# A change to a kernel

A Trainium2 kernel in Tile. Each change is traced through the code before it is run; then its result is given, and at the end why.

## The inputs

From the reference program:

~~~python
D_MODEL = 1024
BATCH = 1
SEQ = 256
DEPTH = 2
GRID_W = 64
CTX_LEN = 256
MIX_W = D_MODEL // 2
N_BRANCH = 4
CHUNK = 128
GMLP_GROUPS = 4
GMLP_GD = MIX_W // GMLP_GROUPS
CONV_W = 31
MLSTM_HEADS = 4
MLSTM_DH = MIX_W // MLSTM_HEADS
QK_CONV = 3
POOL_WINDOWS = (2, 4, 8, 16)
POOL_GD = MIX_W // len(POOL_WINDOWS)
D_FF = 128 * ((8 * D_MODEL // 3 + 127) // 128)
ALPHA = (2 * DEPTH) ** 0.25
BETA = (8 * DEPTH) ** -0.25
LN_EPS = 1e-6
FFN_RES = 0.5
OFF_A = 0
OFF_B = OFF_A + 2 * MIX_W
OFF_C = OFF_B + 2 * MIX_W
OFF_C_GATES = OFF_C + 3 * MIX_W
OFF_C_O = OFF_C_GATES + 4 * MLSTM_HEADS
OFF_D = OFF_C_O + MIX_W
OFF_G = OFF_D + MIX_W
IN_COLS = OFF_G + N_BRANCH * D_MODEL
kernel_name = "hybrid_gated_branch_dit_trunk"
~~~

The reference program's inputs, by name, type and shape:

~~~text
x: float32 [1, 256, 1024]
c: float32 [1, 1024]
ctx: float32 [1, 256, 1024]
c_ctx: float32 [1024]
w_ada: float32 [2, 1024, 9216]
b_ada: float32 [2, 9216]
ln_g: float32 [2, 3, 1024]
ln_b: float32 [2, 3, 1024]
ffn_w_in: float32 [2, 2, 1024, 5632]
ffn_w_out: float32 [2, 2, 2816, 1024]
w_in: float32 [2, 1024, 8720]
b_in: float32 [2, 8720]
gmlp_ln_g: float32 [2, 512]
gmlp_ln_b: float32 [2, 512]
gmlp_ws: float32 [2, 4, 128, 128]
gmlp_bs: float32 [2, 4, 128]
conv_w: float32 [2, 31, 512]
conv_b: float32 [2, 512]
conv_ln_g: float32 [2, 512]
conv_ln_b: float32 [2, 512]
qk_conv_w: float32 [2, 3, 1024]
mlstm_ln_g: float32 [2, 512]
pool_w: float32 [2, 4, 128, 128]
pool_scale: float32 [2, 512]
w_branch: float32 [2, 4, 512, 1024]
w_out: float32 [2, 1024, 1024]
~~~

## The kernel

This version passes the check below. Parts that the changes do not touch are left out, as marked.

~~~python
import math
from contextlib import ExitStack
import numpy as np
import concourse.bass as bass
import concourse.tile as tile
from concourse import mybir
from concourse._compat import with_exitstack
F32 = mybir.dt.float32
F32R = mybir.dt.float32r
AF = mybir.ActivationFunctionType
ALU = mybir.AluOpType
PSUM = bass.MemoryType.PSUM
D = 1024
T = 256
# ... lines 15 to 20 left out
WINS = (2, 4, 8, 16)
# ... lines 22 to 24 left out
OFF_O = 3600
OFF_D = 4112
OFF_G = 4624
# ... lines 28 to 34 stand in the diff
                  ("b_q", 4), ("b_k", 4), ("b_o", 4), ("b_d", 4), ("b_g", 32), ("b_li", 1), ("b_f", 1),
                  ("conv_w", 124), ("conv_b", 4), ("conv_ln_g", 4), ("conv_ln_b", 4), ("qk_w", 24),
                  ("mlstm_g", 4), ("pool_s", 4)):
# ... lines 38 to 44 stand in the diff
    nc = tc.nc
    const = ctx.enter_context(tc.tile_pool(name="const", bufs=1))
    wp = ctx.enter_context(tc.tile_pool(name="wp", bufs=3))
    xp = ctx.enter_context(tc.tile_pool(name="xp", bufs=8))
    bp = ctx.enter_context(tc.tile_pool(name="bp", bufs=33))
    sp = ctx.enter_context(tc.tile_pool(name="sp", bufs=4))
    psm = ctx.enter_context(tc.tile_pool(name="psm", bufs=5, space=PSUM))
    psx = ctx.enter_context(tc.tile_pool(name="psx", bufs=3, space=PSUM))
    uid = [0]
    def nm(s):
        uid[0] += 1
        return f"{s}{uid[0]}"
    def blk(s="b", dt=F32, w=512):
        return bp.tile([128, 520], dt, tag="b", name=nm(s))[:, :w]
    def mmb(s="mm"):
        return psm.tile([128, 512], F32, tag="mm", name=nm(s))
    def aux(s="ax"):
        return psx.tile([128, 512], F32, tag="ax", name=nm(s))
# ... lines 63 to 69 stand in the diff
        if scale is None:
            act(hi, src, AF.Copy)
            tt(out=lo, in0=src, in1=hi.bitcast(F32), op=ALU.subtract)
        else:
            act(hi, src, AF.Copy, scale=scale)
            stt(out=lo, in0=src, scalar=scale, in1=hi.bitcast(F32), op0=ALU.mult, op1=ALU.subtract)
    def wload(ap, n=1024):
        raw = wp.tile([128, 1024], F32, tag="raw", name=nm("raw"), bufs=4)
        nc.sync.dma_start(raw[:, :n], ap)
        hi = wp.tile([128, 1024], F32R, tag="hi", name=nm("hi"), bufs=4)
        lo = wp.tile([128, 1024], F32R, tag="lo", name=nm("lo"), bufs=4)
# ... lines 81 to 93 stand in the diff
        V.memset(ones[n], 1.0 / n)
    one_row = const.tile([64, T], F32, name="one_row")
    V.memset(one_row, 1.0)
    eps = const.tile([128, 1], F32, name="eps")
    V.memset(eps, EPS)
    cur = {}
    def load_c():
# ... lines 101 to 105 left out
        cur["c"] = c.rearrange("p (v d) -> p v d", v=2)
        cur["junk"] = sp.tile([128, D], mybir.dt.bfloat16, tag="pd", name=nm("junk"), bufs=6)
# ... lines 108 to 113 stand in the diff
    pos = const.tile([128, 272], F32, name="pos")
    def col(l, name, i=0, n=1):
        o = _COLS[name][0] + i
        return cols[l][:, o:o + n]
    ah = [const.tile([128, 512], F32, name=f"ah{k}") for k in range(8)]
    mod, gp, bpc, gate = {}, {}, {}, {}
    def mods(l, s):
        m = const.tile([128, 2, 24], F32, name=f"mod{l}{s}")
        mod[l, s] = m
        first = (l, s) == (0, 0)
        order = ([] if first else [c * 8 + k for k in range(8) for c in (1, 0)]) + [16 + k for k in range(8)]
        for n, t in enumerate(order):
            w = wp.tile([128, D], F32, tag="raw", name=nm("ada"), bufs=4)
# ... lines 127 to 149 left out
    bg = []
    def pump(n):
        while n > 0 and bg:
            try:
                next(bg[0])
                n -= 1
            except StopIteration:
                bg.pop(0)
    def finish(g):
        for _ in g:
            pass
        if g in bg:
            bg.remove(g)
    def vcols(s):
        return slice(s * T, s * T + T)
    class Norm:
        def __init__(self, n, tiles, pre=False):
            self.n, self.tiles, self.pre, self.bc = n, tiles, pre, {}
        def arrive(self, m, cs):
# ... lines 169 to 175 stand in the diff
                tt(out=d[:, cs], in0=d[:, cs], in1=self.sh[:, cs], op=ALU.subtract)
            if m == 0 and self.pre:
# ... lines 178 to 184 stand in the diff
                self.q = sq
            else:
                if m == 1:
                    self.s = blk("lns")
                tt(out=self.q[:, cs], in0=self.q[:, cs], in1=sq[:, cs], op=ALU.add)
                tt(out=self.s[:, cs], in0=(self.tiles[0] if m == 1 else self.s)[:, cs], in1=d[:, cs], op=ALU.add)
        def finish(self, s):
            H = slice(0, 64)
# ... lines 193 to 217 stand in the diff
    def start(mid):
        xh, xl = xtiles()
        g = const.tile([128, 2, 8], F32, name="gp00")
        b = const.tile([128, 8, 2], F32, name="bp00")
        m = const.tile([128, 2, 8], F32, name="sc00")
        p = aux("shift")
        tiles, rows = [], None
        ws = {}
# ... lines 226 to 232 left out
        for u in range(4):
            wa = []
            for k in (2 * u, 2 * u + 1):
                wa.append(wp.tile([128, D], F32, tag="raw", name=nm("ada"), bufs=4))
                nc.sync.dma_start(wa[-1], I["wada"][0, 8 + k])
            for k in (2 * u, 2 * u + 1):
                nc.sync.dma_start(ah[k], I["xc"][k])
            if u < 3:
                load(u + 1)
            if u % 2 == 0:
# ... lines 243 to 249 stand in the diff
                w = wa[k % 2]
                for v in range(2):
# ... lines 252 to 258 stand in the diff
                pk = (pos[:, 4 * k:4 * k + 4].rearrange("p (r c) -> p r c", c=1) if k < 4 else
                      pos[:, 16 + (k - 4) * 64:80 + (k - 4) * 64].rearrange("p (r c) -> p r c", r=1))
                G_.tensor_tensor(out=x3, in0=x3, in1=pk.to_broadcast([128, 4, 64]), op=ALU.add)
                xf = blk("xf")
# ... lines 263 to 277 left out
        return xh, xl, tiles
    alg = {}
    class Boundary:
# ... lines 281 to 292 stand in the diff
            a = alg[self.ls]
            c = vcols(v)
            if v in self.keep:
                for k in range(8):
                    act(ah[k][:, c], ah[k][:, c], AF.Identity, scale=a[:, 0, k:k + 1], bias=a[:, 1, k:k + 1])
        def later(self, order):
# ... lines 299 to 315 stand in the diff
            w, k = w[k // 4], k % 4
        return w[:, k * 128:k * 128 + 128]
    def mmk(tiles, xh, xl, c):
        n = len(xh)
# ... lines 320 to 357 left out
        tiles = []
# ... lines 359 to 366 left out
        tiles = []
        for h in range(2):
            raw = wp.tile([128, D], F32, tag="raw", name=nm("raw"), bufs=4)
# ... lines 370 to 375 left out
    def ffn(l, w, bd, first, cs, order, np_, nm_=1):
        s = 2 * w
        nrm = Norm(1024, ah, True)
        xh, xl = first[:2] if bd is None else (bd.xh, bd.xl)
        rest = None
        for pi, (j0, j1) in enumerate(PARTS):
            gh, gl = [], []
            j = j0
            while j < j1:
                js = list(range(len(first[2]) // 2 if bd is None else 2)) if j == 0 else [j]
                tiles = first[2] if j == 0 and bd is None else ffn_tiles(l, w, js)
                if j == 0 and bd is not None:
                    head_tiles(tiles, bd, order, cs)
                elif j == 0:
                    mmk(tiles, xh, xl, cs)
                else:
                    for t in tiles:
                        mmk([t], xh, xl, cs)
                for i, jj in enumerate(js):
                    sg = blk("sg")
                    act(sg[:, cs], tiles[2 * i][0][:, cs], AF.Silu)
                    tt(out=sg[:, cs], in0=sg[:, cs], in1=tiles[2 * i + 1][0][:, cs], op=ALU.mult)
                    a, b = blk("gh", F32R), blk("gl", F32R)
                    split(a[:, cs], b[:, cs], sg[:, cs])
                    gh.append(a)
                    gl.append(b)
                    pump(np_)
                j += len(js)
            if pi == 0:
                finish_gate(l, s)
            fin = pi == len(PARTS) - 1
            def evac(m, p, c, vs):
                resid(m, p, l, s, vs)
                if fin:
                    nrm.arrive(m, c)
                pump(nm_)
            rest = out_tiles(lambda m: wload(I["ffn_out"][l, w, m, :, j0 * 128:j1 * 128], (j1 - j0) * 128),
                             gh, gl, cs, order, evac, LAG if fin and len(order) > 1 else 0)
        return nrm, rest
    mgen = {(l, s): mods(l, s) for l in range(DEPTH) for s in range(3)}
    def finish_gate(l, s):
        if (l, s) not in gate:
# ... lines 418 to 450 stand in the diff
            return p
        def tokproj(grp, toks):
            ps = {t: mmb() for t in toks}
            for i in range(4):
                wh, wl = chunk((grp, i))
                for t in toks:
                    for kk in range(2):
                        k = 2 * i + kk
# ... lines 459 to 467 stand in the diff
        def padded(w, s="pd"):
            if 2 * w <= 520:
                return blk(s, F32, 2 * w).rearrange("p (s t) -> p s t", t=w)
            t = sp.tile([128, 2, 286], F32, tag="pd", name=nm(s), bufs=6)
# ... lines 472 to 477 left out
        yd = {}
        def pool_in():
# ... lines 480 to 499 left out
            def run():
                for g in (3, 2, 1, 0):
# ... lines 502 to 519 left out
                    for s in range(nset):
                        tt(out=dv[:, s], in0=dv[:, s], in1=iv, op=ALU.mult)
                    yield
                    tt(out=dv, in0=dv, in1=ph[g][:, :nset, lo:lo + T], op=ALU.subtract)
                    yield
                    dh, dl = blk("dh", F32R), blk("dl", F32R)
                    split(dh[:, cs], dl[:, cs], dst[:, cs])
                    yield
                    p = aux()
                    c = slice(g * 128, g * 128 + 128)
                    mm3(p[:, cs], pwh[:, c], pwl[:, c], dh[:, cs], dl[:, cs], True, True)
                    f = blk("yd")
                    act(f[:, cs], p[:, cs], AF.Copy, scale=col(l, "pool_s", g))
# ... lines 533 to 535 left out
        yb = []
        def conv_in():
# ... lines 538 to 542 left out
            for i in range(4):
# ... lines 544 to 547 left out
                pg = inproj("Bg", i)
                th = blk("th")
                act(th[:, cs], pg[:, cs], AF.Tanh, scale=0.5, bias=hb[:, i:i + 1])
                pb = blk("pb")
# ... lines 552 to 565 stand in the diff
                        for n, _, av in two:
                            stt(out=av, in0=ap_[n][:, :nset, j:j + T], scalar=wv[:, n * 31 + j:n * 31 + j + 1], in1=av,
                                op0=ALU.mult, op1=ALU.add)
                            yield
                    for n, a, _ in two:
                        acc.append(a)
                        nrm.arrive(n, cs)
                        yield
                for v in order_x:
                    nrm.finish(v)
# ... lines 576 to 582 stand in the diff
                    stt(out=acc[i][:, cs], in0=th[:, cs], scalar=1.0, in1=acc[i][:, cs], op0=ALU.add, op1=ALU.mult)
                    yb.append(acc[i])
                    yield
            return run()
        ya = []
        def gmlp_in():
            rows = {n: row(n) for n in ("bgv", "gg", "gb", "bs")}
            ps = tokproj("Av", toks)
            vt = {}
            for t in toks:
# ... lines 593 to 595 left out
                vt[t] = b
            ut = []
            for i in range(4):
                p = inproj("Au", i)
# ... lines 600 to 606 stand in the diff
                mv = sp.tile([128, 4, 2], F32, tag="gmv", name=nm("gmv"), bufs=1)
                for t in toks:
                    st = small(6, "gst")
                    V.bn_stats(st, vt[t])
                    V.bn_aggr(mv[:, t], st)
                    yield
                lo, hi = toks[0], toks[-1] + 1
                rs = sp.tile([128, 4], F32, tag="grs", name=nm("grs"), bufs=1)
# ... lines 615 to 617 left out
                for t in toks:
                    ts(out=vt[t], in0=vt[t], scalar1=mv[:, t, 0:1], scalar2=rs[:, t:t + 1],
                       op0=ALU.subtract, op1=ALU.mult)
                    tt(out=vt[t], in0=vt[t], in1=rows["gg"], op=ALU.mult)
                    tt(out=vt[t], in0=vt[t], in1=rows["gb"], op=ALU.add)
                    yield
                for g in range(4):
# ... lines 625 to 631 stand in the diff
                       in1=rows["bs"][:, c].unsqueeze(1).to_broadcast([128, nb, 128]), op=ALU.add)
                    tt(out=ut[g][:, cs], in0=z[:, cs], in1=ut[g][:, cs], op=ALU.mult)
                    ya.append(ut[g])
                    yield
            return run()
        yc = []
        KSC = (MW // 4) ** -0.5
        R = slice(0, 64)
        dirs = ((0, slice(0, 32)), (1, slice(32, 64)))
        X = {}
        kq = {}
# ... lines 643 to 660 left out
        def gates_v_in():
            raw = wp.tile([128, 1024], F32, tag="raw", name=nm("raw"), bufs=4)
            nc.sync.dma_start(raw[:, :128], I["w_gt"][l])
            hi = wp.tile([128, 1024], F32R, tag="hi", name=nm("hi"), bufs=4)
            lo = wp.tile([128, 1024], F32R, tag="lo", name=nm("lo"), bufs=4)
            G_.memset(hi.bitcast(F32), 0.0)
            G_.memset(lo.bitcast(F32), 0.0)
            h8, l8 = hi.rearrange("p (k c) -> p k c", c=128), lo.rearrange("p (k c) -> p k c", c=128)
            r8 = raw[:, :128].rearrange("p (k c) -> p k c", c=16)
            for i, o in ((0, 0), (1, 64), (2, 32), (3, 96)):
                split(h8[:, :, o:o + 4], l8[:, :, o:o + 4], r8[:, :, 4 * i:4 * i + 4])
            pgt = mmb("gt")
            for k in range(8):
                mm3(pgt, h8[:, k], l8[:, k], xh[k], xl[k], k == 0, k == 7)
            li, f = blk("li"), blk("lf")
            ts(out=li[R], in0=pgt[R], scalar1=col(l, "b_li")[R], scalar2=None, op0=ALU.add)
            V.tensor_copy(f[R], pgt[64:128])
            ts(out=f[R], in0=f[R], scalar1=col(l, "b_f")[R], scalar2=None, op0=ALU.add)
            X["li"], X["f"] = li, f
            vaug = sp.tile([128, 2080], F32, tag="big", name=nm("vaug"), bufs=1).rearrange("p (t h c) -> p t h c", t=4, h=4)
            G_.memset(vaug[:, :, :, 128:130], 1.0)
            X["v"] = vaug
            bv = row("bv")
            ps = tokproj("v", range(4))
            for t in range(4):
                tt(out=vaug[:, t, :, 0:128], in0=b3(ps[t]), in1=b3(bv), op=ALU.add)
            return rows_run()
        def rows_run():
            def view(t, r, s, d):
                x = t[r, s * T:s * T + T]
                return x if d == 0 else x[:, ::-1]
            li, f, e = X["li"], X["f"], blk("e")
            stt(out=e[R], in0=f[R], scalar=-1.0, in1=f[R], op0=ALU.mult, op1=ALU.min)
            act(e[R], e[R], AF.Exp)
            act(e[R], e[R], AF.Ln, bias=1.0)
            stt(out=f[R], in0=f[R], scalar=0.0, in1=e[R], op0=ALU.min, op1=ALU.subtract)
            yield
# ... lines 698 to 720 stand in the diff
            for t in toks:
                nc.tensor.transpose(pcv[:, 0, t], a[R, t * 128:t * 128 + 128], ident[R, R])
                nc.tensor.transpose(pcv[:, 1, t], mt[R, t * 128:t * 128 + 128], ident[R, R])
            pw_ = aux("wcol")
# ... lines 725 to 727 left out
            cb = sp.tile([128, 2, 4, 64], F32, tag="colb", name=nm("colb"), bufs=1)
            tl = slice(toks[0], toks[-1] + 1)
            V.tensor_copy(cb[:, 0, tl], pcv[:, 0, tl])
            ts(out=cb[:, 1, tl], in0=pcv[:, 1, tl], scalar1=-1.0, scalar2=88.0, op0=ALU.mult, op1=ALU.min)
# ... lines 732 to 738 stand in the diff
            conv3("k", h, every, inproj("k", h, every), col(l, "b_k", h))
# ... lines 740 to 746 stand in the diff
                nc.tensor.transpose(pk[:, st * 128:st * 128 + 128], k[:, st * 128:st * 128 + 128], ident)
            kw = blk("kw")
            kwv = kw.rearrange("p (d s k) -> p d s k", d=2, k=128)
            for d in range(2):
                for st in range(2):
                    act(kwv[:, d, st], pk[:, st * 128:st * 128 + 128], AF.Copy, scale=wc[:, st, 32 * d + h:32 * d + h + 1])
            yield
            pC = aux("C")
# ... lines 755 to 761 stand in the diff
            cf = 0.25 * KSC
            for s in sets:
# ... lines 764 to 770 stand in the diff
                qkv = b3(qk)
                Sx = []
                qw = blk("qw") if s == 1 else None
# ... lines 774 to 780 stand in the diff
                    tt(out=mkv, in0=rw, in1=masks[:, d:d + 1].to_broadcast([128, 2, 128]), op=ALU.add)
                    Ev = b3(blk("E")[:, :384])
                    mid = (rw[:, 1], 0) if d == 0 else (rw[:, 0], 1)
                    for i, (src, st) in enumerate(((mkv[:, 0], 0), mid, (mkv[:, 1], 1))):
                        act(Ev[:, i], src, AF.Exp, scale=-1.0, bias=cb[:, 0, 2 * s + st, c:c + 1])
                    yield
                    if d == 0:
                        tt(out=Ev[:, 0:2], in0=Ev[:, 0:2], in1=qkv[:, 0:2], op=ALU.mult)
                        tt(out=Ev[:, 2], in0=Ev[:, 2], in1=qkv[:, 3], op=ALU.mult)
                    else:
                        tt(out=Ev[:, 0], in0=Ev[:, 0], in1=qkv[:, 0], op=ALU.mult)
                        tt(out=Ev[:, 1:3], in0=Ev[:, 1:3], in1=qkv[:, 2:4], op=ALU.mult)
# ... lines 793 to 799 stand in the diff
                    t = 2 * s + ti
                    pn_ = aux("num")
                    pv = pn_[:, :260].rearrange("p (d c) -> p d c", c=130)
                    for d in range(2):
# ... lines 804 to 807 left out
                        ops = [(Sx[d][:, bi], vaug[:, 2 * s + st, h, 0:129]) for bi, st in terms]
# ... lines 809 to 815 stand in the diff
                    tt(out=dn, in0=pv[:, :, 128], in1=dn, op=ALU.max)
                    V.reciprocal(dn, dn)
                    c = slice(h * 128, h * 128 + 128)
# ... lines 819 to 828 stand in the diff
                mv = sp.tile([128, 4, 2], F32, tag="hmv", name=nm("hmv"), bufs=2)
                for h in range(4):
                    st = small(6, "hst")
                    V.bn_stats(st, hs[t][:, h * 128:h * 128 + 128])
                    V.bn_aggr(mv[:, h], st)
                rs = small(4, "hrs")
                ts(out=rs, in0=mv[:, :, 1], scalar1=EPS, scalar2=None, op0=ALU.add)
                act(rs, rs, AF.Sqrt)
                V.reciprocal(rs, rs)
                for h in range(4):
                    c = slice(h * 128, h * 128 + 128)
# ... lines 840 to 860 stand in the diff
                split(a[:, cs], b[:, cs], y[k][:, cs], scale)
                yh.append(a)
                yl.append(b)
            for m2 in range(4):
                bh, bl = chunk(("br", i * 4 + m2))
                for mm_ in range(2):
                    m = 2 * m2 + mm_
                    pg = inproj("G", i * 8 + m)
                    pp = mmb()
                    for k in range(4):
                        c = slice(k * 256 + mm_ * 128, k * 256 + mm_ * 128 + 128)
                        mm3(pp[:, cs], bh[:, c], bl[:, c], yh[k][:, cs], yl[k][:, cs], k == 0, k == 3)
                    th = blk("th")
                    act(th[:, cs], pg[:, cs], AF.Tanh, scale=0.5, bias=hbg[:, i * 8 + m:i * 8 + m + 1])
                    if first:
                        mg.append(blk("mg"))
                        stt(out=mg[m][:, cs], in0=th[:, cs], scalar=1.0, in1=pp[:, cs], op0=ALU.add, op1=ALU.mult)
# ... lines 878 to 914 stand in the diff
            split(a[:, cs], b[:, cs], mg[k][:, cs], 0.5)
            gh.append(a)
            gl.append(b)
        finish_gate(l, 1)
        nrm = Norm(1024, ah, True)
# ... lines 920 to 922 left out
        rest = out_tiles(lambda m: chunk(("o2", m)), gh, gl, cs, order_x, evac, LAG if nset > 1 else 0)
        return nrm, rest
    full, xonly = slice(0, 512), slice(T, 512)
# ... lines 926 to 932 stand in the diff
    nrm, rest = mixer(0, bd, full, (0, 1), order)
# ... lines 934 to 943 stand in the diff
    nrm, rest = mixer(1, bd, xonly, (1,), order)
    bd = Boundary(nrm, 1, 1, 1, 2, (1,), rest)
# ... lines 946 to 956 stand in the diff
    t = np.arange(T)
# ... lines 958 to 965 left out
def _kmaj(w):
    K, n = w.shape
# ... lines 968 to 986 left out
        lo, hi = w // 2, w - 1 - w // 2
# ... lines 988 to 1055 left out
~~~

## The check

Each version is built for the chip and then run in the instruction-level simulator with its race detector on. The run must end, and the outputs must be finite and agree with the reference within bounds. A version can fail by a data race, a semaphore race, a deadlock, NaN or inf, wrong values, a read of memory that it has not written, or a refusal by the build. The simulator fills memory that was never written with NaN and refuses most reads of bytes that still belong to an earlier tile. Tile gives a tile its slot at its first write; tiles of one tag take their slots in the order in which the code first writes them, while other ready work may be reordered; a deadlock over slots is found when the kernel is built.

## Change 1, to the kernel above

~~~diff
--- before.py
+++ after.py
@@ -28,7 +28,10 @@
 PARTS = ((0, 6), (6, 14), (14, 22))
 LAG = 3
 AHEAD = 1
-MID = (1, 2, 3)
+HEAD = 3
+PUMPS = ((3, 2), (3, 2), (3, 0))
+PLAIN = [('G', 24), ('G', 26), ('G', 28), ('G', 30), ('o', 3), ('Ba', 3), ('G', 16), ('o', 0), ('G', 31), ('Au', 1), ('G', 15), ('G', 25), ('G', 22), ('Au', 3)]
+MID = (1, 2)
 _COLS = {}
 _n = 0
 for _name, _c in (("ln_g", 24), ("ln_b", 24), ("b_ada", 72), ("b_u", 4), ("b_a", 4), ("b_gt", 4),
@@ -38,7 +41,11 @@
     _COLS[_name] = (_n, _c)
     _n += _c
 NCOL = _n
-SLICES = ((8, 4, 8, 8, 8, 10), (8, 4, 8, 8, 8, 10))
+ORDER = ('B mD A V mA K O mB mC', 'B mD A V mA K O mB mC')
+LEAD = (0, 0)
+SLOW = 1.1
+CHUNKS = {"A": ("Av", "Au"), "V": ("v",), "O": ("o",)}
+MERGE = {"mA": 0, "mB": 1, "mC": 2, "mD": 3}
 ROWS = ("bv", "bgv", "gg", "gb", "bs")
 @with_exitstack
 def trunk_kernel(ctx: ExitStack, tc: tile.TileContext, I: dict, out: bass.AP):
@@ -63,7 +70,20 @@
     def small(w, s="s"):
         return sp.tile([128, w], F32, tag=f"s{w}", name=nm(s))
     V, S, G_ = nc.vector, nc.scalar, nc.gpsimd
-    tt, ts, stt = V.tensor_tensor, V.tensor_scalar, V.scalar_tensor_tensor
+    work = {"pe": 0.0, "v": 0.0}
+    def size(ap):
+        return math.prod(ap.shape[1:])
+    def counted(f, fix, per):
+        def g(*a, **k):
+            work["v"] += fix + per * size(k["out"] if "out" in k else a[0])
+            return f(*a, **k)
+        return g
+    tt, stt = (counted(f, 70, 1.05) for f in (V.tensor_tensor, V.scalar_tensor_tensor))
+    ts, scan = counted(V.tensor_scalar, 70, 0.55), counted(V.tensor_tensor_scan, 70, 1.05)
+    def mm(o, w, x, **kw):
+        n = size(o)
+        work["pe"] += n * 1.69 if w.dtype == F32 else max(n * 0.42, 108 if n > 128 else 213)
+        nc.tensor.matmul(o, w, x, **kw)
     def act(o, i, f, **kw):
         S.activation(o, i, f, **kw)
     def split(hi, lo, src, scale=None):
@@ -81,13 +101,18 @@
         split(hi[:, :n], lo[:, :n], raw[:, :n])
         return hi, lo
     def mm3(ps, wh, wl, xh, xl, start, stop):
-        nc.tensor.matmul(ps, wh, xh, start=start, stop=False)
-        nc.tensor.matmul(ps, wh, xl, start=False, stop=False)
-        nc.tensor.matmul(ps, wl, xh, start=False, stop=stop)
+        mm(ps, wh, xh, start=start, stop=False)
+        mm(ps, wh, xl, start=False, stop=False)
+        mm(ps, wl, xh, start=False, stop=stop)
     ident = const.tile([128, 128], F32, name="ident")
     masks = const.tile([128, 2, 128], F32, name="masks")
     def sel(r):
         return ident[0:64, r:r + 1].to_broadcast([64, 128])
+    identr = const.tile([64, 64], F32R, name="identr")
+    def spread(o, c, hi, lo):
+        w = identr[:, c:c + 1].to_broadcast([64, 128])
+        mm(o, w, hi, start=True, stop=False)
+        mm(o, w, lo, start=False, stop=True)
     ones = {}
     for n in (512, 1024):
         ones[n] = const.tile([128, 128], F32, name=f"ones{n}")
@@ -108,6 +133,7 @@
     ccol = const.tile([128, 8, 2], F32, name="ccol")
     nc.sync.dma_start(ccol, I["ccol"])
     nc.sync.dma_start(ident, I["ident"])
+    act(identr, ident[0:64, 0:64], AF.Copy)
     act(ccol, ccol, AF.Silu)
     load_c()
     cols = [const.tile([128, NCOL], F32, name=f"cols{l}") for l in range(DEPTH)]
@@ -169,7 +195,7 @@
             d = self.tiles[m]
             if m == 0:
                 p = aux("sh")
-                nc.tensor.matmul(p[:, cs], ones[self.n], d[:, cs], start=True, stop=True)
+                mm(p[:, cs], ones[self.n], d[:, cs], start=True, stop=True)
                 self.sh = blk("sh")
                 act(self.sh[:, cs], p[:, cs], AF.Copy, scale=self.n / 128.0)
             if m == 0 or not self.pre:
@@ -178,7 +204,10 @@
                 for t in self.tiles[1:]:
                     tt(out=t[:, cs], in0=t[:, cs], in1=self.sh[:, cs], op=ALU.subtract)
             sq = blk("sq")
-            act(sq[:, cs], d[:, cs], AF.Square)
+            if m == len(self.tiles) - 1 and self.pre:
+                tt(out=sq[:, cs], in0=d[:, cs], in1=d[:, cs], op=ALU.mult)
+            else:
+                act(sq[:, cs], d[:, cs], AF.Square)
             if m == len(self.tiles) - 2 and self.pre:
                 act(sp.tile([128, 1], F32, tag="dmy", name=nm("dmy"), bufs=1), sq[:, cs.start:cs.start + 1], AF.Sqrt)
             if m == 0:
@@ -193,25 +222,28 @@
             p = aux("st")
             for i, x in enumerate((self.q, self.s)):
                 for q in range(2):
-                    nc.tensor.matmul(p[32 * q:32 * q + 32, i * 128:i * 128 + 128], ones[self.n][:, 0:32],
+                    mm(p[32 * q:32 * q + 32, i * 128:i * 128 + 128], ones[self.n][:, 0:32],
                                      x[:, s * T + q * 128:s * T + q * 128 + 128], start=True, stop=True)
             e2, mu = p[H, 0:128], p[H, 128:256]
+            m = sp.tile([64, 128], F32, tag="lnm", name=nm("lnm"), bufs=2)
             v = sp.tile([64, 128], F32, tag="lnv", name=nm("lnv"), bufs=2)
-            r = sp.tile([64, 2, 128], F32, tag="lnr", name=nm("lnr"), bufs=2)
-            act(v, mu, AF.Square)
+            b, c = aux("bcm"), aux("bcr")
+            act(m, mu, AF.Copy)
+            tt(out=v, in0=m, in1=m, op=ALU.mult)
+            for q in range(2):
+                mm(b[:, q * 128:q * 128 + 128], sel(32 * q), m, start=True, stop=True)
             tt(out=v, in0=e2, in1=v, op=ALU.subtract)
             act(v, v, AF.Sqrt, bias=eps[H])
-            V.reciprocal(r[:, 0], v)
-            tt(out=r[:, 1], in0=mu, in1=r[:, 0], op=ALU.mult)
-            b = aux("bc")
-            bv = b.rearrange("p (j q t) -> p j q t", j=2, q=2)
+            V.reciprocal(v, v)
             for q in range(2):
-                nc.tensor.matmul(bv[:, :, q], sel(32 * q), r, start=True, stop=True)
-            self.bc[s] = b
-        def z(self, m, s, o):
+                mm(c[:, q * 128:q * 128 + 128], sel(32 * q), v, start=True, stop=True)
+            self.bc[s] = b[:, 0:T], c[:, 0:T]
+        def center(self, m, s, o):
             c = vcols(s)
-            tt(out=o[:, c], in0=self.tiles[m][:, c], in1=self.bc[s][:, 0:T], op=ALU.mult)
-            tt(out=o[:, c], in0=o[:, c], in1=self.bc[s][:, T:], op=ALU.subtract)
+            tt(out=o[:, c], in0=self.tiles[m][:, c], in1=self.bc[s][0], op=ALU.subtract)
+        def scale(self, m, s, o):
+            c = vcols(s)
+            tt(out=o[:, c], in0=o[:, c], in1=self.bc[s][1], op=ALU.mult)
     def xtiles():
         return ([xp.tile([128, 512], F32R, tag="xh", name=nm("xh")) for _ in range(8)],
                 [xp.tile([128, 512], F32R, tag="xl", name=nm("xl")) for _ in range(8)])
@@ -243,7 +275,7 @@
                 rows = aux("row")
             r = rows[0:2, (u % 2) * 256:(u % 2) * 256 + 256]
             for i in range(8):
-                nc.tensor.matmul(r, ccol[:, i], ws[u][i // 2][:, (i % 2) * 256:(i % 2) * 256 + 256], start=i == 0, stop=i == 7)
+                mm(r, ccol[:, i], ws[u][i // 2][:, (i % 2) * 256:(i % 2) * 256 + 256], start=i == 0, stop=i == 7)
             rs = blk("row")[0:2, 0:256]
             act(rs, r, AF.Copy)
             for k in (2 * u, 2 * u + 1):
@@ -252,7 +284,7 @@
                     V.tensor_tensor_reduce(out=cur["junk"], in0=w, in1=cur["c"][:, v], scale=1.0, scalar=0.0,
                                            op0=ALU.mult, op1=ALU.add, accum_out=m[:, v, k:k + 1])
                 ts(out=g[:, :, k], in0=m[:, :, k], scalar1=col(0, "b_ada", 8 + k), scalar2=1.0, op0=ALU.add, op1=ALU.add)
-                nc.tensor.matmul(p[:, 2 * k:2 * k + 2], rs[:, (k % 2) * 128:(k % 2) * 128 + 128], ident[0:2, 0:2],
+                mm(p[:, 2 * k:2 * k + 2], rs[:, (k % 2) * 128:(k % 2) * 128 + 128], ident[0:2, 0:2],
                                  start=True, stop=True)
                 act(b[:, k], p[:, 2 * k:2 * k + 2], AF.Identity, bias=col(0, "b_ada", k))
                 x3 = ah[k][:, T:].rearrange("p (r c) -> p r c", c=64)
@@ -281,12 +313,15 @@
         def __init__(self, nrm, l, s, nl, ns_, keep, rest):
             self.nrm, self.ls, self.nx, self.keep, self.rest = nrm, (l, s), (nl, ns_), keep, rest
             self.xh, self.xl = xtiles()
+            self.xf = {}
         def apply(self, v, ks):
             nrm = self.nrm
             c = vcols(v)
             for k in ks:
                 z, xf = ah[k], blk("xf")
-                nrm.z(k, v, z)
+                if v:
+                    self.xf[k] = xf
+                nrm.scale(k, v, z)
                 act(xf[:, c], z[:, c], AF.Identity, scale=gp[self.nx][:, v, k:k + 1], bias=bpc[self.nx][:, v, k:k + 1])
                 split(self.xh[k][:, c], self.xl[k][:, c], xf[:, c])
         def carry(self, v):
@@ -299,17 +334,24 @@
             for v in order:
                 if v not in self.keep:
                     for k in range(8):
+                        self.nrm.center(k, v, ah[k])
                         self.apply(v, range(k, k + 1))
                         yield
         def prep(self, v):
             if v not in self.nrm.bc:
                 self.nrm.finish(v)
-                self.apply(v, range(2))
+                for k in range(HEAD):
+                    self.nrm.center(k, v, ah[k])
+                self.apply(v, range(HEAD))
+                for k in range(HEAD, 8):
+                    self.nrm.center(k, v, ah[k])
                 for w, go in self.rest:
                     go()
                     self.nrm.finish(w)
-                self.apply(v, range(2, 8))
+                self.apply(v, range(HEAD, 8))
             else:
+                for k in range(8):
+                    self.nrm.center(k, v, ah[k])
                 self.apply(v, range(8))
     def ktile(w, k):
         if isinstance(w, list):
@@ -418,33 +460,64 @@
             finish(mgen[l, s])
     def mixer(l, bd, cs, sets, order):
         xh, xl = bd.xh, bd.xl
-        sl = SLICES[l]
+        tasks = []
+        work.update(pe=0.0, v=0.0)
+        def pump():
+            while tasks and work["v"] * SLOW < work["pe"] + LEAD[l]:
+                t = tasks[0]
+                try:
+                    next(t[2])
+                except StopIteration:
+                    tasks.remove(t)
+        def push(name, g):
+            tasks.append((steps.index(name), len(tasks), g))
+            tasks.sort(key=lambda t: t[:2])
+        def finish(name):
+            for t in [t for t in tasks if t[0] <= steps.index(name)]:
+                for _ in t[2]:
+                    pass
+                tasks.remove(t)
         nset = len(sets)
         N = nset * T
         hasctx = 0 in sets
         order_x = [v for v in order if v in sets]
         every = slice(0, 512)
-        plan = [(g, i) for i in range(4) for g in ("Ba", "Bg")]
-        for i, grp in ((3, "Av Au v"), (0, "kq"), (1, "o"), (2, "o2 o2")):
-            for m2 in range(4):
-                plan += [("br", i * 4 + m2), ("G", i * 8 + 2 * m2), ("G", i * 8 + 2 * m2 + 1)]
-            if grp == "kq":
-                plan += [(g, h) for h in range(4) for g in ("k", "q")]
-            elif grp == "o2 o2":
-                plan += [("o2", m) for m in range(8)]
+        steps = ORDER[l].split()
+        plan = []
+        for n in steps:
+            if n in MERGE:
+                i = MERGE[n]
+                for m2 in range(4):
+                    plan += [("br", i * 4 + m2), ("G", i * 8 + 2 * m2), ("G", i * 8 + 2 * m2 + 1)]
+            elif n in CHUNKS:
+                plan += [(g, h) for g in CHUNKS[n] for h in range(4)]
             else:
-                plan += [(g, h) for g in grp.split() for h in range(4)]
+                plan += [(g, h) for h in range(4) for g in {"B": ("Ba", "Bg"), "K": ("k", "q")}[n]]
+        plan += [("o2", m) for m in range(8)]
         ready = {}
         def chunk(key):
             n = plan.index(key)
             for x in plan[n:n + 1 + AHEAD]:
                 if x not in ready:
                     w = I["w_" + x[0]][l]
-                    ready[x] = wload(w[x[1] // 4, x[1] % 4] if x[0] == "br" else w[x[1]])
+                    w = w[x[1] // 4, x[1] % 4] if x[0] == "br" else w[x[1]]
+                    if plain(x):
+                        ready[x] = wp.tile([128, 1024], F32, tag="raw", name=nm("raw"), bufs=4)
+                        nc.sync.dma_start(ready[x], w)
+                    else:
+                        ready[x] = wload(w)
+            pump()
             return ready[key]
+        def plain(key):
+            return not hasctx and key in PLAIN
         def inproj(grp, i, c=cs):
-            wh, wl = chunk((grp, i))
+            w = chunk((grp, i))
             p = mmb()
+            if plain((grp, i)):
+                for k in range(8):
+                    mm(p[:, c], w[:, k * 128:k * 128 + 128], bd.xf[k][:, c], start=k == 0, stop=k == 7)
+                return p
+            wh, wl = w
             for k in range(8):
                 q = slice(k * 128, k * 128 + 128)
                 mm3(p[:, c], wh[:, q], wl[:, q], xh[k][:, c], xl[k][:, c], k == 0, k == 7)
@@ -459,9 +532,9 @@
                         q = slice(kk * 512, kk * 512 + 512)
                         c = slice(t * 128, t * 128 + 128)
                         st, sp_ = k == 0, k == 7
-                        nc.tensor.matmul(ps[t], xh[k][:, c], wh[:, q], start=st, stop=False)
-                        nc.tensor.matmul(ps[t], xl[k][:, c], wh[:, q], start=False, stop=False)
-                        nc.tensor.matmul(ps[t], xh[k][:, c], wl[:, q], start=False, stop=sp_)
+                        mm(ps[t], xh[k][:, c], wh[:, q], start=st, stop=False)
+                        mm(ps[t], xl[k][:, c], wh[:, q], start=False, stop=False)
+                        mm(ps[t], xh[k][:, c], wl[:, q], start=False, stop=sp_)
             return ps
         def v3(ap):
             return ap.rearrange("p (s t) -> p s t", t=T)
@@ -552,14 +625,15 @@
                 act(pb[:, cs], pa[:, cs], AF.Identity, bias=col(l, "b_a", i))
                 stt(out=ap_[i][:, :nset, 15:271], in0=v3(th[:, cs]), scalar=1.0, in1=v3(pb[:, cs]),
                     op0=ALU.add, op1=ALU.mult)
-                pump(sl[5])
+                pump()
+            pre = [blk("cacc") for _ in range(4)]
             def run():
                 acc = []
                 nrm = Norm(512, acc)
                 for i in (0, 2):
                     two = []
                     for n in (i, i + 1):
-                        a = blk("cacc")
+                        a = pre[n]
                         act(v3(a[:, cs]), ap_[n][:, :nset, 0:T], AF.Identity, scale=wv[:, n * 31:n * 31 + 1], bias=col(l, "conv_b", n))
                         two.append((n, a, v3(a[:, cs])))
                     for j in range(1, 31):
@@ -576,7 +650,8 @@
                     yield
                 for i in range(4):
                     for v in order_x:
-                        nrm.z(i, v, acc[i])
+                        nrm.center(i, v, acc[i])
+                        nrm.scale(i, v, acc[i])
                     act(acc[i][:, cs], acc[i][:, cs], AF.Identity, scale=col(l, "conv_ln_g", i), bias=col(l, "conv_ln_b", i))
                     th = blk("th")
                     act(th[:, cs], acc[i][:, cs], AF.Tanh, scale=0.5)
@@ -600,7 +675,7 @@
                 u = blk("gu")
                 act(u[:, cs], p[:, cs], AF.Gelu_apprx_tanh, bias=col(l, "b_u", i))
                 ut.append(u)
-                pump(sl[1])
+                pump()
             ws = blk("ws")
             nc.sync.dma_start(ws, I["gmlp_ws"][l])
             def run():
@@ -625,7 +700,7 @@
                     c = slice(g * 128, g * 128 + 128)
                     p = aux()
                     for t in toks:
-                        nc.tensor.matmul(p[:, t * 128:t * 128 + 128], vt[t][:, c], ws[:, c], start=True, stop=True)
+                        mm(p[:, t * 128:t * 128 + 128], vt[t][:, c], ws[:, c], start=True, stop=True)
                     z = blk("gz")
                     nb = len(toks)
                     tt(out=z[:, cs].rearrange("p (b t) -> p b t", t=128), in0=p[:, cs].rearrange("p (b t) -> p b t", t=128),
@@ -698,23 +773,26 @@
             b, M = blk("bcs"), blk("M")
             for s in range(2):
                 for d, r in dirs:
-                    V.tensor_tensor_scan(view(b, r, s, d), one_row[r], view(f, r, s, d), 0.0, op0=ALU.mult, op1=ALU.add)
+                    scan(view(b, r, s, d), one_row[r], view(f, r, s, d), 0.0, op0=ALU.mult, op1=ALU.add)
             a = li
             tt(out=a[R], in0=li[R], in1=b[R], op=ALU.subtract)
             yield
             m0, mend = small(1, "m0"), small(1, "mend")
             for d, r in dirs:
-                V.tensor_tensor_scan(view(M, r, 0, d), view(a, r, 0, d), view(a, r, 0, d), 0.0, op0=ALU.max, op1=ALU.max)
+                scan(view(M, r, 0, d), view(a, r, 0, d), view(a, r, 0, d), 0.0, op0=ALU.max, op1=ALU.max)
                 x = T - 1 if d == 0 else 0
                 tt(out=m0[r], in0=b[r, x:x + 1], in1=M[r, x:x + 1], op=ALU.add)
                 ts(out=mend[r], in0=M[r, x:x + 1], scalar1=-1.0, scalar2=None, op0=ALU.mult)
-                V.tensor_tensor_scan(view(M, r, 1, d), view(a, r, 1, d), view(a, r, 1, d), m0[r], op0=ALU.max, op1=ALU.max)
+                scan(view(M, r, 1, d), view(a, r, 1, d), view(a, r, 1, d), m0[r], op0=ALU.max, op1=ALU.max)
             yield
             mt = f
             tt(out=mt[R, cs], in0=b[R, cs], in1=M[R, cs], op=ALU.add)
             wr = e
             act(wr[R, 0:T], a[R, 0:T], AF.Exp, bias=mend[R])
             act(wr[R, T:], M[R, T:], AF.Exp, bias=m0[R], scale=-1.0)
+            two = [blk("Mw", F32R) for _ in range(4)]
+            split(two[0][R, cs], two[1][R, cs], M[R, cs])
+            split(two[2][R, T:], two[3][R, T:], wr[R, T:])
             yield
             pc = aux("cols")
             pcv = pc.rearrange("p (x t r) -> p x t r", x=2, r=64)
@@ -732,7 +810,7 @@
             act(cb[:, 1, tl], cb[:, 1, tl], AF.Exp)
             wc = sp.tile([128, 2, 64], F32, tag="wcols", name=nm("wcols"), bufs=1)
             V.tensor_copy(wc, pwv)
-            X.update(cb=cb, wc=wc, M=M, wr=wr)
+            X.update(cb=cb, wc=wc, M=two[:2], w=two[2:])
             X["hs"] = {t: blk("hs") for t in toks}
             yield
         def kq_in(h):
@@ -740,7 +818,7 @@
             conv3("q", h, cs, inproj("q", h), col(l, "b_q", h))
             return head_run(h)
         def head_run(h):
-            cb, wc, M, wr, hs, vaug = (X[n] for n in ("cb", "wc", "M", "wr", "hs", "v"))
+            cb, wc, (Mh, Ml), (wh, wl), hs, vaug = (X[n] for n in ("cb", "wc", "M", "w", "hs", "v"))
             q, k = kq["q", h], kq["k", h]
             pk = aux("kT")
             for st in range(2):
@@ -755,7 +833,7 @@
             pCv = pC[:, :260].rearrange("p (d c) -> p d c", c=130)
             for d in range(2):
                 for st in range(2):
-                    nc.tensor.matmul(pCv[:, d, :129], kwv[:, d, st], vaug[:, st, h, 0:129], start=st == 0, stop=st == 1)
+                    mm(pCv[:, d, :129], kwv[:, d, st], vaug[:, st, h, 0:129], start=st == 0, stop=st == 1)
             cst = blk("cst", w=260).rearrange("p (d c) -> p d c", c=130)
             act(cst[:, :, 0:129], pCv[:, :, 0:129], AF.Copy, scale=0.5 * KSC)
             yield
@@ -764,7 +842,7 @@
                 o = s * T
                 pq = aux("qk")
                 for st in range(2):
-                    nc.tensor.matmul(pq[:, st * T:st * T + T], k[:, o + st * 128:o + st * 128 + 128], q[:, o:o + T],
+                    mm(pq[:, st * T:st * T + T], k[:, o + st * 128:o + st * 128 + 128], q[:, o:o + T],
                                      start=True, stop=True)
                 qk = blk("qk")
                 act(qk, pq, AF.Copy, scale=cf)
@@ -774,7 +852,7 @@
                 for d in range(2):
                     c = 32 * d + h
                     pB = aux("M")
-                    nc.tensor.matmul(pB[:, :T], sel(c), M[R, o:o + T], start=True, stop=True)
+                    spread(pB[:, :T], c, Mh[R, o:o + T], Ml[R, o:o + T])
                     rw = b3(pB[:, :T])
                     mk = blk("mk")
                     mkv = b3(mk[:, :T])
@@ -793,7 +871,7 @@
                     Sx.append(Ev)
                     if s == 1:
                         pW = aux("w")
-                        nc.tensor.matmul(pW[:, :T], sel(c), wr[R, T:], start=True, stop=True)
+                        spread(pW[:, :T], c, wh[R, T:], wl[R, T:])
                         stt(out=qw[:, d * T:d * T + T], in0=q[:, T:], scalar=0.5, in1=pW[:, :T], op0=ALU.mult, op1=ALU.mult)
                     yield
                 for ti in range(2):
@@ -809,7 +887,7 @@
                         if s == 1:
                             ops.append((qw[:, d * T + ti * 128:d * T + ti * 128 + 128], cst[:, d, 0:129]))
                         for n, (x, y) in enumerate(ops):
-                            nc.tensor.matmul(pv[:, d, 0:129], x, y, start=n == 0, stop=n == len(ops) - 1)
+                            mm(pv[:, d, 0:129], x, y, start=n == 0, stop=n == len(ops) - 1)
                     dn = small(2, "dn")
                     em = cb[:, 1, t].rearrange("p (d x) -> p d x", x=32)[:, :, h]
                     stt(out=dn, in0=pv[:, :, 128], scalar=-1.0, in1=em, op0=ALU.mult, op1=ALU.max)
@@ -819,10 +897,17 @@
                     act(hs[t][:, c], pv[:, 0, 0:128], AF.Copy, scale=dn[:, 0:1])
                     stt(out=hs[t][:, c], in0=pv[:, 1, 0:128], scalar=dn[:, 1:2], in1=hs[t][:, c], op0=ALU.mult, op1=ALU.add)
                     yield
+        og = []
+        def o_in():
+            ob = sp.tile([128, 4], F32, tag="ob", name=nm("ob"), bufs=1)
+            ts(out=ob, in0=col(l, "b_o", 0, 4), scalar1=0.5, scalar2=None, op0=ALU.mult)
+            for h in range(4):
+                po = inproj("o", h)
+                og.append(blk("og"))
+                act(og[h][:, cs], po[:, cs], AF.Tanh, scale=0.5, bias=ob[:, h:h + 1])
+                pump()
         def mlstm_out():
             hs = X["hs"]
-            ob = sp.tile([128, 4], F32, tag="ob", name=nm("ob"), bufs=1)
-            ts(out=ob, in0=col(l, "b_o", 0, 4), scalar1=0.5, scalar2=None, op0=ALU.mult)
             hg = sp.tile([128, 4], F32, tag="hg", name=nm("hg"), bufs=1)
             ts(out=hg, in0=col(l, "mlstm_g", 0, 4), scalar1=0.5, scalar2=None, op0=ALU.mult)
             for t in toks:
@@ -840,21 +925,19 @@
                     ts(out=hs[t][:, c], in0=hs[t][:, c], scalar1=mv[:, h, 0:1], scalar2=rs[:, h:h + 1],
                        op0=ALU.subtract, op1=ALU.mult)
             for h in range(4):
-                po = inproj("o", h)
-                og = blk("og")
-                act(og[:, cs], po[:, cs], AF.Tanh, scale=0.5, bias=ob[:, h:h + 1])
                 p = aux("hT")
                 c = slice(h * 128, h * 128 + 128)
                 for t in toks:
                     nc.tensor.transpose(p[:, t * 128:t * 128 + 128], hs[t][:, c], ident)
                 z = blk("yc")
                 act(z[:, cs], p[:, cs], AF.Copy, scale=hg[:, h:h + 1])
-                stt(out=z[:, cs], in0=og[:, cs], scalar=1.0, in1=z[:, cs], op0=ALU.add, op1=ALU.mult)
+                stt(out=z[:, cs], in0=og[h][:, cs], scalar=1.0, in1=z[:, cs], op0=ALU.add, op1=ALU.mult)
                 yc.append(z)
         mg = []
         hbg = sp.tile([128, 32], F32, tag="hbg", name=nm("hbg"), bufs=1)
         ts(out=hbg, in0=col(l, "b_g", 0, 32), scalar1=0.5, scalar2=None, op0=ALU.mult)
-        def merge(i, y, scale, first, np_):
+        def merge(i, y, scale):
+            first = not mg
             yh, yl = [], []
             for k in range(4):
                 a, b = blk("yh", F32R), blk("yl", F32R)
@@ -878,37 +961,29 @@
                     else:
                         stt(out=th[:, cs], in0=th[:, cs], scalar=1.0, in1=pp[:, cs], op0=ALU.add, op1=ALU.mult)
                         tt(out=mg[m][:, cs], in0=mg[m][:, cs], in1=th[:, cs], op=ALU.add)
-                    pump(np_)
-        def push(g, first=True):
-            if first:
-                bg.insert(0, g)
+                    pump()
+        push("mD", pool_in())
+        for n in steps:
+            finish(n)
+            if n == "B":
+                push("mB", conv_in())
+                if not hasctx:
+                    push("V", bd.later(order))
+            elif n == "A":
+                push("mA", gmlp_in())
+            elif n == "V":
+                push("K", gates_v_in())
+            elif n == "K":
+                for h in range(4):
+                    push("mC", kq_in(h))
+                    pump()
+            elif n == "O":
+                o_in()
             else:
-                bg.append(g)
-            return g
-        gd = push(pool_in())
-        gb = conv_in()
-        finish(gd)
-        push(gb)
-        gx = push(bd.later(order)) if not hasctx else None
-        merge(3, yd, None, True, sl[0])
-        ga = push(gmlp_in())
-        if gx:
-            finish(gx)
-        gr = gates_v_in()
-        finish(ga)
-        push(gr)
-        merge(0, ya, None, False, sl[2])
-        finish(gr)
-        heads = []
-        for h in range(4):
-            heads.append(push(kq_in(h), False))
-            pump(sl[3])
-        finish(gb)
-        merge(1, yb, 0.5, False, sl[4])
-        for g in heads:
-            finish(g)
-        mlstm_out()
-        merge(2, yc, None, False, 0)
+                if n == "mC":
+                    mlstm_out()
+                i = MERGE[n]
+                merge(i, (ya, yb, yc, yd)[i], 0.5 if n == "mB" else None)
         gh, gl = [], []
         for k in range(8):
             a, b = blk("mh", F32R), blk("ml", F32R)
@@ -926,7 +1001,7 @@
     order = (1, 0)
     x0 = start(first_tiles)
     bg += [mgen[0, 0], mgen[0, 1], mgen[0, 2]]
-    nrm, rest = ffn(0, 0, None, x0, full, order, 3, 2)
+    nrm, rest = ffn(0, 0, None, x0, full, order, *PUMPS[0])
     finish(mgen[0, 1])
     finish(mgen[0, 2])
     bd = Boundary(nrm, 0, 0, 0, 1, (0, 1), rest)
@@ -934,10 +1009,10 @@
     load_c()
     bd = Boundary(nrm, 0, 1, 0, 2, (0, 1), rest)
     bg += [mgen[1, 0], mgen[1, 1], mgen[1, 2]]
-    nrm, rest = ffn(0, 1, bd, None, full, order, 3, 1)
+    nrm, rest = ffn(0, 1, bd, None, full, order, *PUMPS[1])
     finish(mgen[1, 0])
     bd = Boundary(nrm, 0, 2, 1, 0, (0, 1), rest)
-    nrm, rest = ffn(1, 0, bd, None, full, order, 3, 1)
+    nrm, rest = ffn(1, 0, bd, None, full, order, *PUMPS[2])
     finish(mgen[1, 1])
     finish(mgen[1, 2])
     bd = Boundary(nrm, 1, 0, 1, 1, (1,), rest)
@@ -946,11 +1021,15 @@
     nrm, rest = ffn(1, 1, bd, None, xonly, (1,), 0, 0)
     nrm.finish(1)
     for k in range(8):
-        z = blk("z")
-        nrm.z(k, 1, z)
-        o = blk("o")
-        ts(out=o[:, xonly], in0=z[:, xonly], scalar1=col(1, "ln_g", 16 + k), scalar2=col(1, "ln_b", 16 + k),
-           op0=ALU.mult, op1=ALU.add)
+        nrm.center(k, 1, ah[k])
+    for k in range(8):
+        z, o = ah[k], blk("o")
+        nrm.scale(k, 1, z)
+        g, b = col(1, "ln_g", 16 + k), col(1, "ln_b", 16 + k)
+        if k % 2:
+            ts(out=o[:, xonly], in0=z[:, xonly], scalar1=g, scalar2=b, op0=ALU.mult, op1=ALU.add)
+        else:
+            act(o[:, xonly], z[:, xonly], AF.Identity, scale=g, bias=b)
         nc.sync.dma_start(out[k], o[:, xonly])
 def _pos_table():
     q = D // 4
~~~

### Trace

1. The hunks in order.
- Constants: `HEAD`, `PUMPS`, `PLAIN`, `ORDER`; `MID` becomes (1, 2).
- Counted wrappers for `tt`, `stt`, `ts`, `scan`; `mm` wraps matmul.
- `identr` (F32R, const pool) and `spread`.
- `Norm.arrive`: the last square moves to VectorE.
- `Norm.finish`: tag "lnm" added, "lnr" removed; three `aux` tiles (`p`, `b`, `c`) instead of two; `z` splits into `center` and `scale`.
- `Boundary`: `self.xf` keeps `blk("xf")` tiles; new order of centring.
- Mixer: local `pump`, `push`, `finish`; `plan` built from `ORDER`; plain weights stay in tag "raw" and multiply `bd.xf`.
- `pre` handles for "cacc"; `two`, four F32R tiles of tag "b"; `o_in` keeps four "og" tiles.
- New driver loop; output tail centres `ah` in place.

2. `identr` and `spread`. `act(identr, ident[0:64, 0:64], AF.Copy)` follows the `ident` DMA and writes all 64×64. `c = 32 * d + h` is at most 35. `split(two[0][R, cs], ...)` covers columns 0:512 in layer 0 and 256:512 in layer 1. The reads `Mh[R, o:o + T]` use `s in sets`, so layer 1 reads only 256:512. `wh[R, T:]` is written by the second split. Both matmul operands are F32R written by ScalarE or VectorE, as `split` produces them. Each `spread` has its own bank, with `start=True` then an accumulate. The data is covered.

3. `Norm.finish` values. `m` copies `mu`; `b` gets `sel(32 * q)` times `m` in columns 0:128 and 128:256. The second `start=True` clears bits only, and nothing accumulates afterwards. `tt(out=v, in0=e2, in1=v)` has one PSUM input. `center` then `scale` gives (x − mu)·r, equal to the old x·r − mu·r.

4. PSUM slots in `prep`. `psx` has `bufs=3`. `finish(1)` takes `p`, `b`, `c`. `p` is released after `tt(out=v, in0=e2, ...)`. All eight centres for v=1 precede `self.nrm.finish(w)`, so `b` is released too. `c` stays until `apply(v, range(HEAD, 8))`. `finish(0)` therefore needs p′, then b′, with `c` live: three slots. c′ is written after the subtract that frees p′, giving `c`, b′, c′: three again. This fits exactly, and in code order the early centring loop is what closes it.

5. PSUM slots in the convolution norm. `for v in order_x: nrm.finish(v)` runs twice in layer 0, and `center`/`scale` come only after both.
- `finish(1)`: p1, b1, c1; p1 frees. Live: b1, c1.
- `finish(0)`: p0 takes the third slot. Live: b1, c1, p0.
- b0 needs a fourth. Its first write is `mm(b[:, ...], sel(32 * q), m, ...)`, which depends only on `m`. p0 is freed by `tt(out=v, in0=e2, in1=v, op=ALU.subtract)`, which does not depend on b0, so p0 can free first and b0 takes that slot. Live: b1, c1, b0.
- c0 needs a slot. b1's last reader is `nrm.center(3, 1, acc[3])`; c1's is `nrm.scale(3, 1, acc[3])`.

6. Does freeing b1 depend on c0? The loop is `for i in range(4): for v in order_x: nrm.center(i, v, acc[i]); nrm.scale(i, v, acc[i])`. `center(i, 1)` touches `acc[i][:, 256:512]` and b1 only. `scale(0, 0)` needs c0 and touches `acc[0]`. The four `center(i, 1)` are each the first access in the loop to `acc[i]`, because `order` is (1, 0) and v=1 comes first. None has a data dependency on c0. Since other ready work may be reordered, `center(1..3, 1)` can run ahead of the stalled `scale(0, 0)`, free b1, and let c0 be written. The cycle exists only in strict program order. A later `aux` tile of tag "ax" waits behind c0 and clears with it. This closes, with no slack.

7. Layer 1, context norm. `Boundary(nrm, 1, 0, 1, 1, (1,), rest)` keeps only v=1. `prep(1)` runs `finish(0)` through `rest`, leaving b′ and c′ live. Their readers are in `later`, now `center` and `apply` per k. It is pushed by `push("V", bd.later(order))` after step "B", so two of three `aux` slots stay held until then. Before the change one was held. The pool branch uses `p = aux()` per group, written by `mm3` and freed by its `act`, so one spare slot serves it in turn. `later` depends on `ah`, b′, c′, an "xf" block and the `xh`/`xl` tiles, and is drained by `finish("V")` at the latest. Sorting puts mD (1), V (3), mA (4), mB (7), so the gMLP run and the convolution norm are traced after `later` ends. One slot suffices.

8. Plain weights. `plain` holds only when `not hasctx`, so `cs` is 256:512, and `bd.xf[k]` is stored `if v`, written at `vcols(1)`. `later` runs v=0 and does not overwrite the dictionary. All plain keys (G, o, Ba, Au) are read through `inproj`; none is a `tokproj` group. Lines 538 to 547, which fetch "Ba", are left out. A raw tile lives across one look-ahead (`AHEAD = 1`) in four slots, and the consecutive plain keys G 24–25 and 30–31 hold at most two or three.

9. Tag "b", 33 slots, layer 1. The eight "xf" tiles live until G 31, 22 and 16; the last plain G key lies in "mC" (16, 22). At "mC": xf 8, `mg` 8, `yc` 4 replacing "og" 4, `hs` 2, `yh`/`yl` 8, `th`: about 31 at the worst, and `hs` frees as `yc` fills. At "mB" in layer 1: xf 8, `mg` 8, og 4, acc 4, yh/yl 8 give 32, plus `hs`, `two` 4 and head temporaries if heads are unfinished.

10. That count needs care. acc[k] frees as each split completes, so acc plus yh/yl peak near 8 to 9, not 12: 8+8+4+9+1 = 30, plus `hs` 2 = 32, plus `two` 4 = 36 if heads remain open during "mB". Task order matters: `finish("mB")` drains the convolution first, since index 7 precedes 8, and heads are pumped only once `tasks[0]` reaches them. `kq` storage (lines 643 to 660) is left out. Whether the heads finish before the "mB" merge depends on the `work` counters; the convolution's 120 `stt` of about 340 each are 41k against far more PE work in layer 1 across the B, mD, A, V, mA steps, so it ends early and heads are pumped during K and O. In layer 0: `mg` 8, og 4, `hs` 4, `two` 4, yh/yl 9, `th` 1 = 30, leaving three slots for heads that need `kw`, `cst`, `qk`, `qw`, two "E" and `mk`. There the `stt` cost about 608 each (73k). If a head is open during that merge, the live set passes 33; yh/yl free only after the last `m2`, whose `th` tiles are first written in code order behind the head's blocked tiles. That is a cycle. A head's `cst`, `qk`, `qw` and "E" tiles span yields, so 30 + 4 or more is reached whenever heads are pumped inside "mB".

11. Weighing. Data coverage closes in steps 2, 3 and 8. The PSUM slots close exactly in steps 4 and 7, and in step 6 only by reordering. Step 10 shows tag "b" likely over 33 in layer 0, dependent on pump timing and on lines left out. No race or unwritten read was found; both open risks are slot deadlocks found at build, and together they outweigh a pass. The forecast is a deadlock.

Verdict before the run: it deadlocks (chance of passing: 36 in 100).

### Result

The version deadlocked.

~~~text
DeadlockException: Deadlock detected!
Tile th2487_15010 (needed by I-15011, InstActivation from kernel.py::88) is waiting for a slot of tag 'b' of pool 'bp' (bufs=33); all of that tag's slots are held by cacc2310_14004, cacc2311_14005, cacc2312_14006, cacc2313_14007, e2481_14961, lf2433_14688, li2432_14687, lns2408_14502, mg2331_14076, mg2342_14132, mg2350_14174, mg2357_14231, mg2365_14271, mg2372_14327, mg2378_14363, mg2385_14407, sq2406_14497, xf2217_13392, xf2218_13397, xf2219_13402, xf2229_13519, xf2230_13524, xf2231_13529, xf2232_13534, xf2233_13539, yh2464_14891, yh2466_14895, yh2468_14899, yh2470_14903, yl2465_14892, yl2467 [cut]
Tile mm2505_15116 (needed by I-15117, InstMatmult from kernel.py::86) is waiting for a slot of tag 'mm' of pool 'psm' (bufs=5); all of that tag's slots are held by mm2485_14972, mm2486_14997, mm2496_15033, mm2497_15058, mm2504_15091.
Tile hi2521_15200 (needed by I-15202, InstActivation from kernel.py::88) is waiting for a slot of tag 'hi' of pool 'wp' (bufs=4); all of that tag's slots are held by hi2483_14968, hi2502_15087, hi2512_15146, hi2515_15152.
Tile raw2549_15379 (needed by I-15380, InstDMACopy from kernel.py::98) is waiting for a slot of tag 'raw' of pool 'wp' (bufs=4); all of that tag's slots are held by raw2520_15198, raw2532_15267, raw2535_15273, raw2542_15326.
If the tiles on a line above must be live at the same time, raise bufs= for their tag or give some of them another tag.
  line 1130, in kernel: with tile.TileContext(nc) as tc:
~~~

## Trying a fix

The first line has `th2487` waiting for tag "b": `mg` 8, `xf` 8, `yh` 4, `cacc` 4, `sq`, `lns`, `li`, `lf`, `e` and, past the cut, likely `yl` 4 make 33. Kept `xf` and eight `mg`, with `li`, `lf` and `e` still held and no `og` yet, place it in layer 1's "mA" merge, not step 10's "mB". `yh`/`yl` wait for later chunks, `li`/`lf`/`e` for `bcs` and `M`, `sq`/`lns` for later squares, all behind `th2487`. The other three lines follow. `self.xf[k] = xf` set it off: eight slots, each half used, live until G 22. A repair can give them another home. Layer 1 never reads `ah[k][:, 0:T]` again once `later` has applied it, and `later` ends before `gates_v_in`. Copying there frees all eight without enlarging SBUF.

~~~diff
--- before.py
+++ after.py
@@ -321,5 +321,5 @@
                 z, xf = ah[k], blk("xf")
                 if v:
-                    self.xf[k] = xf
+                    self.xf[k] = xf[:, c]
                 nrm.scale(k, v, z)
                 act(xf[:, c], z[:, c], AF.Identity, scale=gp[self.nx][:, v, k:k + 1], bias=bpc[self.nx][:, v, k:k + 1])
@@ -337,4 +337,6 @@
                         self.nrm.center(k, v, ah[k])
                         self.apply(v, range(k, k + 1))
+                        act(ah[k][:, vcols(v)], self.xf[k], AF.Copy)
+                        self.xf[k] = ah[k][:, vcols(v)]
                         yield
         def prep(self, v):
@@ -516,5 +518,5 @@
             if plain((grp, i)):
                 for k in range(8):
-                    mm(p[:, c], w[:, k * 128:k * 128 + 128], bd.xf[k][:, c], start=k == 0, stop=k == 7)
+                    mm(p[:, c], w[:, k * 128:k * 128 + 128], bd.xf[k], start=k == 0, stop=k == 7)
                 return p
             wh, wl = w
~~~

With the eight `xf` slots back before "mA", the blocked point holds 25, and `bcs`, `M` or the four "Mw" tiles fit. Earlier plain products read either home, both 256 columns wide with equal values. The copies take no slot and follow the last context read of `ah[k]`. The risk is a later count that this deadlock hid: at "mB", open heads beside `og`, `mg`, `yh` and `yl` may still pass 33, though layer 0, with two more `hs`, got through. Chance of passing: 69 in 100.

The patched version passed the check.

The pass confirms that freeing the eight slots before "mA" is enough; the patched version was not run on a chip. It cures the fault and keeps `PLAIN` and the order, at the cost of eight added ScalarE copies in layer 1's `later`. That `ah[k][:, 0:T]` is "never" read again rests partly on the left-out `resid`; the passing outputs agree with it. The run does not measure the margin at "mB".

## Why change 1 failed

Tag "b" has `bufs=33`, and its tiles take slots in the order in which the code first writes them. A tile whose last reader has to wait for a blocked first write of the same tag cannot make room for it. Both come from the code and the build's rule.

Before the change the last reader of an "xf" tile was `split` in `apply`, so each was freed at once. The plain branch of `inproj` gave eight of them readers as late as "mC".

The `yh` and `yl` tiles have the same kind of wait: they are read up to the last `m2`, whose matmuls wait for "mm" slots, and `pg` frees its slot only through the `th` activation.

On a chip. The build stops while the instructions are being ordered, so no program exists and nothing reaches a chip.

The trace in hindsight. The verdict named the right kind of fault and the right tag, but not the place. Step 9 noted that the eight "xf" tiles stay live, yet steps 9 and 10 counted only "mB" and "mC", never "mA".

Step 11 is false where it puts tag "b" "likely over 33 in layer 0": the patched version stores nothing differently in layer 0, and it passes.

Step 10 guessed at pump timing and at the left-out `kq` lines. Its "it ends early" for layer 1's convolution misled: the convolution's norm still held two tiles in "mA". Step 8 left open the "Ba" lines.

Steps 4 and 6 hold: the patched version leaves those lines alone and passes.

To carry over. When a change gives a late reader to tiles of a shared tag, count the live tiles of that tag at every step between the write and the last read, including those held by suspended generators, and add the next tile to be written before comparing with `bufs`. A count above `bufs` deadlocks only where none of the held tiles can be released before that write; a last reader that is ready may still run ahead of it.
